# A change to a kernel

A Trainium2 kernel in raw Bass. Each change is traced through the code before it is run; then its result is given, and at the end why.

## The inputs

From the reference program:

~~~python
D_MODEL = 1024
BATCH = 1
SEQ = 512
DEPTH = 1
DEC_BATCH = 1
DEC_SEQ = 2048
PAST_LEN = 128
MIX_WIDTH = D_MODEL
FOURIER_WIDTH = D_MODEL // 2
N_FOURIER_GROUPS = 4
FOURIER_GROUP = FOURIER_WIDTH // N_FOURIER_GROUPS
HEAD_DIM = 64
N_HEADS = (MIX_WIDTH - FOURIER_WIDTH) // HEAD_DIM
N_KV_HEADS = 2
Q_PER_KV = N_HEADS // N_KV_HEADS
ATTN_WIDTH = N_HEADS * HEAD_DIM
KV_WIDTH = N_KV_HEADS * HEAD_DIM
IN_WIDTH = FOURIER_WIDTH + ATTN_WIDTH + 2 * KV_WIDTH
WINDOW = 128
BLOCK = 128
D_FF = 4 * D_MODEL
LN_EPS = 1e-5
DEEPNORM_ALPHA = (2.0 * DEPTH) ** 0.25
DEEPNORM_BETA = (8.0 * DEPTH) ** -0.25
NEG_BIG = -1e30
kernel_name = 'hymba_fnet_swa_alibi_deepnorm_encoder'
_drawn_inputs = setup_inputs
def setup_inputs(seed: int = 0) -> dict:
    key = jax.random.key(seed)
    ks = jax.random.split(key, 16)
    f32 = jnp.float32
    nrm = lambda k, shape, s: jax.random.normal(k, shape, f32) * s
    return {
        'x_prompt': nrm(ks[0], (BATCH, SEQ, D_MODEL), 1.0),
        'x_sample': nrm(ks[1], (DEC_BATCH, DEC_SEQ, D_MODEL), 1.0),
        'ln_emb_g': 1.0 + nrm(ks[2], (D_MODEL,), 0.02),
        'ln_emb_b': nrm(ks[3], (D_MODEL,), 0.02),
        'w_in': nrm(ks[4], (DEPTH, D_MODEL, IN_WIDTH), D_MODEL ** -0.5),
        'w_fourier': nrm(ks[5], (DEPTH, N_FOURIER_GROUPS, FOURIER_GROUP, FOURIER_GROUP), FOURIER_GROUP ** -0.5),
        'sink_logits': nrm(ks[6], (DEPTH, N_HEADS), 0.5),
        'w_out': nrm(ks[7], (DEPTH, MIX_WIDTH, D_MODEL), DEEPNORM_BETA * MIX_WIDTH ** -0.5),
        'ln_mix_g': 1.0 + nrm(ks[8], (DEPTH, D_MODEL), 0.02),
        'ln_mix_b': nrm(ks[9], (DEPTH, D_MODEL), 0.02),
        'w_ff1': nrm(ks[10], (DEPTH, D_MODEL, D_FF), D_MODEL ** -0.5),
        'w_ff2': nrm(ks[11], (DEPTH, D_FF, D_MODEL), DEEPNORM_BETA * D_FF ** -0.5),
        'ln_ffn_g': 1.0 + nrm(ks[12], (DEPTH, D_MODEL), 0.02),
        'ln_ffn_b': nrm(ks[13], (DEPTH, D_MODEL), 0.02),
    }
def setup_inputs(seed=0):
    import zlib
    import numpy as np
    out = dict(_drawn_inputs(seed))
    spreads = {}
    factors = {'ln_emb_b': 2.796,
     'sink_logits': 8.0,
     'ln_mix_g': 7.653,
     'ln_mix_b': 7.287,
     'ln_ffn_g': 8.284,
     'ln_ffn_b': 7.924}
    for name, (base, spread) in spreads.items():
        noise = np.random.default_rng([zlib.crc32(name.encode()), seed]).standard_normal(out[name].shape)
        drawn = base * np.exp(spread * noise) if base else spread * noise
        out[name] = __import__('jax').numpy.asarray(drawn.astype(out[name].dtype))
    for name, factor in factors.items():
        out[name] = (out[name] * factor).astype(out[name].dtype)
    return out
~~~

## The kernel

This version passes the check below. Parts that the changes do not touch are left out, as marked.

~~~python
import itertools
import math
from contextlib import ExitStack
import numpy as np
import concourse.bass as bass
from concourse import mybir
F32 = mybir.dt.float32
F32R = mybir.dt.float32r
ACT = mybir.ActivationFunctionType
ALU = mybir.AluOpType
P = 128
D = 1024
KT = D // P
SEQS = ((0, 512), (512, 2048))
TOK = sum(s for _, s in SEQS)
GRP = 512
NG = TOK // GRP
# ... lines 18 to 71 left out
def embed_project(nc, held, x, ln_g, ln_b, w_in, ident, ident_d, xn_d, proj_d, w2_d, t_d, w1_d, ws_d, load_mixing, load_first_unit):
    FC = 3 * P
    REST = IN_W - FC
    with ExitStack() as ctx:
# ... lines 76 to 114 left out
        def _(sp):
# ... lines 116 to 138 left out
            def load_up(p):
                sp.wait_ge(t_st[p], 2 * (NG - 1) * 16 + 16)
                sp.dma_start(quad[:, p, :, :], w1_d[p * P:(p + 1) * P, :].rearrange("p (b c) -> p b c", b=4)
                             ).then_inc(quad_ld[p], 16)
            def store_up(p):
                sp.wait_ge(quad_done, 4 * (NG - 1) + p + 1)
# ... lines 145 to 175 left out
            with sp.Fori(0, NG - 1) as g:
                body(g, True)
            body(NG - 1, False)
            for s in range(2):
                sp.wait_ge(t_st[s], 16 * (2 * (NG - 1) + 3))
            for j in range(TPG):
                sp.wait_ge(xn_st[j], 16 * (NG + 1))
            for s in range(4):
                sp.wait_ge(stage_st[s], 16 * (uses(s) * NG + 1))
        @block.gpsimd
        def _(pool):
# ... lines 187 to 208 left out
            with pool.Fori(1, NG) as g:
# ... lines 210 to 212 left out
        def _(dve):
# ... lines 214 to 259 left out
            def up_sums(p):
                b = quad[:, p, :, :]
                dve.wait_ge(quad_ld[p], 16 * (2 * (NG - 1) + 1))
# ... lines 263 to 281 left out
            with dve.Fori(1, NG) as g:
# ... lines 283 to 292 left out
        def _(act):
# ... lines 294 to 323 left out
            with act.Fori(1, NG) as g:
                body(g, False)
        @block.tensor
        def _(pe):
# ... lines 328 to 360 left out
            with pe.Fori(1, NG) as g:
# ... lines 362 to 703 left out
def attend(nc, held, bias_d, ident, operands, load_queries, heads_d, load_w_out, load_first_heads):
# ... lines 705 to 708 left out
    with ExitStack() as ctx:
# ... lines 710 to 731 left out
        k_rounded, k_split = al.sem("k_rounded"), al.sem("k_split")
# ... lines 733 to 736 left out
        pt_done, p_t_done = al.sem("pt_done"), al.sem("p_t_done")
        pv_done, sink_arg, sink_exp = al.sem("pv_done"), al.sem("sink_arg"), al.sem("sink_exp")
        o_nrm_done = al.sem("o_nrm_done")
        tr_done, ot_done, ot_st = al.sem("tr_done"), al.sem("ot_done"), al.sems("ot_st", 2)
        block = al.block()
        FIRST, MID, LAST = (1, 2), (0, 1, 2), (0, 1)
        firsts = [t // P for t, _ in SEQS]
        lasts = [(t + s) // P - 1 for t, s in SEQS]
        def window(b):
            return FIRST if b in firsts else LAST if b in lasts else MID
        def blocks(eng, body):
            b = 0
            while b < NB:
                run = 0
                while b and b + run + 1 < NB and window(b + run) == MID and window(b + run + 1) == MID:
                    run += 1
                if run >= 4:
                    pairs = run // 2
                    with eng.Fori(0, pairs) as i:
                        for j in range(2):
                            body(i * 2 + (b + j), (b + j) % 2, MID, MID)
                    b += 2 * pairs
                else:
                    body(b, b % 2, window(b), window(b + 1) if b + 1 < NB else None)
                    b += 1
        def wait(eng, sem, count):
            if not isinstance(count, int) or count > 0:
                eng.wait_ge(sem, count)
        def at(stage, b, s, h, kbs, nxt):
            h += AHEAD[stage]
            if h >= NH:
                return (b + 1, 1 - s, h - NH, nxt) if nxt else None
            return (b, s, h, kbs) if h >= 0 else None
        def steps(eng, step, before):
            for h in range(-AHEAD["scores"], 0):
                step(0, 0, h, window(0), window(1))
            def body(b, s, kbs, nxt):
                for h in range(NH):
                    before(b, s, h, nxt)
                    step(b, s, h, kbs, nxt)
            blocks(eng, body)
        def v_bank(i):
            return pt[:, i, :] if i < 3 else sc[:, i - 3, :]
        def turned_v(i):
            return v_bank(i).rearrange("p (b v d) -> p b v d", v=NKV, d=HD)
        passed, passed_pool, passed_dve = al.sem("passed"), al.sem("passed_pool"), al.sem("passed_dve")
        heads_v = heads_d[FOUR:, :].rearrange("(k p) t -> p k t", p=P)
        @block.sync
        def _(sp):
            sp.dma_start(bias[:], bias_d).then_inc(bias_in, 16)
            load_w_out(sp)
            def store(b, s, kbs, nxt):
                sp.wait_ge(ot_done, b + 1)
                sp.sem_inc(passed, 1)
                sp.dma_start(heads_v[:, :, bass.ds(b * P, P)], ot[:, s, :, :]).then_inc(ot_st[s], 16)
            blocks(sp, store)
            for s in range(2):
                sp.wait_ge(ot_st[s], 16 * (NB // 2))
        @block.gpsimd
        def _(pool):
            def load_q(b, s):
                wait(pool, q_split, b - 1)
                load_queries(pool, b, s)
            def round_q(b, s):
                wait(pool, sc_done, (b - 1) * NH)
                pool.sem_inc(passed_pool, 1)
                pool.wait_ge(q_ld[s], (b - s) * 16 + 32)
                pool.sem_inc(passed_pool, 1)
                pool.tensor_copy(qs[:, s, :, :], q_raw[:, s, :, :]).then_inc(q_rounded, 1)
            round_q(0, 0)
            round_q(1, 1)
            def body(b, s, kbs, nxt):
                if not isinstance(b, int) or b + 2 < NB:
                    load_q(b + 2, s)
                if not isinstance(b, int) or b + 2 < NB:
                    round_q(b + 2, s)
            blocks(pool, body)
            pool.wait_ge(ot_st[0], 16 * 3)
            load_first_heads(pool)
        @block.vector
# ... lines 817 to 827 stand in the diff
                                  ALU.subtract).then_inc(q_split, 1)
            def add_bias(b, s, h, kbs):
                w = len(kbs) * P
                wait(dve, pt_done, b * NH + h - 3)
                dve.wait_ge(sc_done, b * NH + h + 1)
                dve.sem_inc(passed_dve, 1)
                dve.tensor_tensor_reduce(prob[:, h % 4, 0:w], sc[:, h % 2, 0:w],
                                         bias[:, h, kbs[0] * P:kbs[0] * P + w], 1.0, neg_sink[:, h:h + 1],
                                         ALU.add, ALU.min, nmax[:, s, h:h + 1]).then_inc(biased, 1)
            def denominators(b, s):
                dve.wait_ge(sink_exp, b + 1)
                dve.tensor_tensor(den[:, s, :], esum[:, s, :], esink[:, s, :], ALU.add)
                dve.drain()
                dve.reciprocal(rden[:, s, :], den[:, s, :])
                dve.drain()
            def normalise(b, s):
                wait(dve, tr_done, b - 1)
                dve.wait_ge(pv_done, b * NH + NH)
                dve.tensor_tensor(o_nrm[:, s, :, :], pv[:, s, :, :],
                                  rden[:, s, :].unsqueeze(2).to_broadcast([P, NH, HD]), ALU.mult
                                  ).then_inc(o_nrm_done, 1)
            def sink_minus_max(b, s):
                dve.drain()
                dve.tensor_tensor(esink[:, s, :], nmax[:, s, :], neg_sink[:], ALU.subtract
                                  ).then_inc(sink_arg, 1)
            def step(b, s, h, kbs, nxt):
                if (now := at("bias", b, s, h, kbs, nxt)):
                    add_bias(*now)
            def before(b, s, h, nxt):
# ... lines 857 to 862 stand in the diff
                    sink_minus_max(b, s)
                if h == 5:
                    denominators(b, s)
            dve.drain()
            dve.wait_ge(bias_in, 16)
            rest_q(0, 0)
            steps(dve, step, before)
# ... lines 870 to 879 stand in the diff
            def exponentials(b, s, h, kbs):
                w = len(kbs) * P
                act.wait_ge(biased, b * NH + h + 1)
                act.activation(prob[:, h % 4, 0:w], prob[:, h % 4, 0:w], ACT.Exp, bias=nmax[:, s, h:h + 1],
                               scale=-1.0, accum_out=esum[:, s, h:h + 1]).then_inc(exp_done, 1)
            def high_p(b, s, h, kbs):
                w = len(kbs) * P
                wait(act, pv_done, b * NH + h - 3)
                act.wait_ge(pt_done, b * NH + h + 1)
                act.copy(p_t[:, h % 4, 0:w], pt[:, PT_BANK[h], 0:w]).then_inc(p_t_done, 1)
            def sinks(b, s):
                act.wait_ge(sink_arg, b + 1)
                act.activation(esink[:, s, :], esink[:, s, :], ACT.Exp).then_inc(sink_exp, 1)
            def outputs(b, s):
                act.wait_ge(tr_done, b + 1)
                wait(act, ot_st[s], (b - s) * 8)
                act.copy(ot[:, s, :, :], tr[:]).then_inc(ot_done, 1)
            def step(b, s, h, kbs, nxt):
                for stage, work in (("exp", exponentials), ("high", high_p)):
                    if (now := at(stage, b, s, h, kbs, nxt)):
# ... lines 900 to 905 stand in the diff
                    outputs(b - 1, 1 - s)
            steps(act, step, before)
            outputs(NB - 1, (NB - 1) % 2)
        @block.tensor
        def _(pe):
            def scores(b, s, h, kbs):
                w = len(kbs) * P
# ... lines 913 to 918 stand in the diff
                          ).then_inc(sc_done, 1)
            def turn(b, s, h, kbs):
                wait(pe, p_t_done, b * NH + (h - PT_BACK[h] + 1))
                pe.wait_ge(exp_done, b * NH + h + 1)
                for i in range(len(kbs)):
                    mm = pe.transpose(pt[:, PT_BANK[h], i * P:(i + 1) * P], prob[:, h % 4, i * P:(i + 1) * P],
                                      ident[:])
                mm.then_inc(pt_done, 1)
            def values(b, s, h, kbs):
                if h == 0:
                    wait(pe, o_nrm_done, b - 1)
                pe.wait_ge(p_t_done, b * NH + h + 1)
                for i, kb_ in enumerate(kbs):
                    mm = pe.matmul(pv[:, s, h, :], p_t[:, h % 4, i * P:(i + 1) * P],
                                   v_rows[:, bass.ds(b + (kb_ - 1), 1), h // QPK, :], start=i == 0,
                                   stop=i == len(kbs) - 1)
                mm.then_inc(pv_done, 1)
            def outputs(b, s):
                wait(pe, ot_done, b)
                pe.wait_ge(o_nrm_done, b + 1)
                flat = o_nrm[:, s, :, :].rearrange("p h d -> p (h d)")
                for i in range(4):
                    mm = pe.transpose(tr[:, i, :], flat[:, i * P:(i + 1) * P], ident[:])
                mm.then_inc(tr_done, 1)
            pe.wait_ge(v_ld, 16)
            for i in range(NG):
                for j in range(TPG):
                    tok = slice((i * TPG + j) * P, (i * TPG + j + 1) * P)
# ... lines 947 to 953 stand in the diff
                    if (now := at(stage, b, s, h, kbs, nxt)):
                        work(*now)
            def before(b, s, h, nxt):
                if h == 5 and not (isinstance(b, int) and b == 0):
                    outputs(b - 1, 1 - s)
            steps(pe, step, before)
            outputs(NB - 1, (NB - 1) % 2)
def shape_constants():
    out = {"ident": np.eye(P, dtype=np.float32)}
    turn = 2 * np.pi * (np.outer(np.arange(P), np.arange(P)) % P) / P
    out["chan"] = np.stack([np.cos(turn), np.sin(turn)], axis=1).astype(np.float64) / math.sqrt(P)
    for i, (_, n) in enumerate(SEQS):
        q = n // 4
        s = np.arange(1, q + 1)[:, None]
        even, odd = 2 * np.arange(q + 2)[None, :], 2 * np.arange(q)[None, :] + 1
        half_row = np.where(s == q, 0.5, 1.0) / math.sqrt(n)
        def arg(t):
            return 2 * np.pi * (s * t % n) / n
        out[f"table{i}"] = np.concatenate([np.cos(arg(even)) * (even <= n // 2), np.sin(arg(odd)), np.cos(arg(odd)),
                                           np.sin(arg(even[:, :q]))], 1) * half_row
    rel = np.arange(3 * P)[None, :] - P - np.arange(P)[:, None]
    slope = 2.0 ** (-8.0 * (np.arange(NH) + 1) / NH)
    dist = np.abs(rel)
    out["bias"] = np.where(dist[:, None, :] <= P, slope[None, :, None] * dist[:, None, :], BIG)
    return {k: v.astype(np.float32) for k, v in out.items()}
def mix_rows(n):
    g, q, half = pair_of(n // 2)[0], pair_of(n // 2)[1], n % 2
    tok0 = UP_GROUPS[g][0] + half * UP_GROUPS[g][1] + q * P
    return slice(tok0, tok0 + P)
def mix_out(nc, held, xn_d, heads_d, ln_g, ln_b, ident, place, place2, w_ld, x1_d, xb_d, first_tiles, load_x_first,
            load_w_first):
    with ExitStack() as ctx:
        al = Phase(nc, ctx, "d", held)
        gain, shift, b12 = place2[:, 0:D], place2[:, D:2 * D], place2[:, 2 * D:2 * D + 4 * P]
        yg = place2[:, 2 * D + 4 * P:4 * D + 4 * P].rearrange("p (s c) -> p s c", s=2)
        eps = al.sb("eps", [P, 1])
        mhalf = al.sb("mhalf", [P, 1])
        w_hi = al.sb("w_hi", [P, KT, D], F32R)
        w_lo = al.sb("w_lo", [P, KT, D], F32R)
        h_raw, xn, h_ld, xn_ld = first_tiles
        h_hi = al.sb("h_hi", [P, 2, KT, P], F32R)
        h_lo = al.sb("h_lo", [P, 2, KT, P], F32R)
        y = al.sb("y", [P, 2, D])
        x1 = al.sb("x1", [P, 2, D])
        mixed = place[:, 0:2 * 7 * 4 * P].rearrange("p (s j c) -> p s j c", s=2, j=7)
        stats = al.sb("stats", [P, 2, 2, 6])
        mv = al.sb("mv", [P, 2, 2])
        var_eps = al.sb("var_eps", [P, 2])
        rstd = al.sb("rstd", [P, 2])
        mix = al.ps("mix", [P, 2, 2, 512])
        turn = al.ps("turn", [P, 2, 2, 512])
        const_in, const_set = al.sem("const_in"), al.sem("const_set")
        w_hi_done, w_split = al.sem("w_hi_done"), al.sem("w_split")
        h_hi_done, h_split = al.sem("h_hi_done"), al.sem("h_split")
        mix_done, y_done = al.sem("mix_done"), al.sem("y_done")
        stats_done, var_done, rstd_done = al.sem("stats_done"), al.sem("var_done"), al.sem("rstd_done")
        x1_done, x1_st = al.sem("x1_done"), al.sems("x1_st", 2)
        turned, quarters_done, mixed_done = al.sem("turned"), al.sem("quarters_done"), al.sem("mixed_done")
        mixed_st = al.sems("mixed_st", 2)
        heads_v = heads_d.rearrange("(k p) t -> p k t", p=P)
        w_raw = [place[:, k * D:(k + 1) * D] for k in range(KT)]
        block = al.block()
        @block.sync
        def _(sp):
            sp.dma_start(gain, ln_g.partition_broadcast(P)).then_inc(const_in, 16)
            sp.dma_start(shift, ln_b.partition_broadcast(P)).then_inc(const_in, 16)
            for n in range(NT):
                sp.wait_ge(x1_done, n + 1)
                sp.dma_start(x1_d[mix_rows(n), :], x1[:, n % 2, :]).then_inc(x1_st[n % 2], 16)
                if n % 2 and n > 2:
                    q = n // 2 - 1
                    sp.wait_ge(mixed_done, q + 1)
                    sp.dma_start(xb_d[q], mixed[:, q % 2, :, :]).then_inc(mixed_st[q % 2], 16)
                if n == 13:
                    load_w_first(sp)
            sp.wait_ge(mixed_done, NT // 2)
            sp.dma_start(xb_d[NT // 2 - 1], mixed[:, (NT // 2 - 1) % 2, :, :]).then_inc(mixed_st[(NT // 2 - 1) % 2], 16)
            for s in range(2):
                sp.wait_ge(x1_st[s], 16 * (NT // 2))
                sp.wait_ge(mixed_st[s], 16 * (NT // 4))
# ... lines 1034 to 1183 left out
def mlp_up(nc, held, xb_d, w1_d, ws_d, h_d, first, h_st, h_sum_st, load_down):
# ... lines 1185 to 1188 left out
    with ExitStack() as ctx:
# ... lines 1190 to 1231 left out
        def _(sp):
# ... lines 1233 to 1255 left out
            def body(g, p, s, start, end):
# ... lines 1257 to 1265 left out
                if not end:
                    if not (g == LAST and isinstance(p, int) and p == NP - 2):
                        load_w(n + 2, s, 0 if isinstance(p, int) and p == NP - 2 else p + 2)
# ... lines 1269 to 1295 left out
        def _(dve):
# ... lines 1297 to 1337 left out
            def body(g, p, s, start, end):
# ... lines 1339 to 1354 left out
                if g == 0 and not start and not end:
                    w_sums(n + 1, 1 - s, isinstance(p, int) and p == 1)
# ... lines 1357 to 1391 left out
        def _(act):
# ... lines 1393 to 1398 left out
            def wa_high_sum(g, n, s):
                if g:
                    act.wait_ge(w_sum_ld, (n - NP) * 16 + 48)
                elif isinstance(n, int) and n < 2:
# ... lines 1403 to 1762 left out
def build(nc, d, s, y):
    held = []
    with ExitStack() as ctx:
# ... lines 1766 to 1773 left out
        k_ld = [nc.alloc_semaphore(f"c_k_ld{g}") for g in range(NG)]
# ... lines 1775 to 1785 left out
        with ExitStack() as stages:
            q_ld = [nc.alloc_semaphore(f"c_q_ld{slot}") for slot in range(2)]
            q_view = s["proj"][FOUR:KROW, :].rearrange("(h d) t -> d h t", d=HD)
            def load_keys_values(sp):
                for g in range(NG):
# ... lines 1791 to 1878 left out
~~~

## The check

Each version is built for the chip and then run in the instruction-level simulator with its race detector on. The run must end, and the outputs must be finite and agree with the reference within bounds. A version can fail by a data race, a semaphore race, a deadlock, NaN or inf, wrong values, a read of memory that it has not written, or a refusal by the build. The simulator fills memory that was never written with NaN and refuses most reads of bytes that still belong to an earlier tile.

## Change 1, to the kernel above

~~~diff
--- before.py
+++ after.py
@@ -817,11 +817,12 @@
         def _(dve):
             dve.wait_ge(snk_in, 16)
             dve.tensor_scalar(neg_sink[:], snk[:], -1.0, None, ALU.mult)
-            for g in range(NG):
+            def k_rest(g):
                 tok = slice(g * GRP, (g + 1) * GRP)
                 dve.wait_ge(k_rounded, g + 1)
                 dve.tensor_tensor(kb[:, :, tok], k_raw[:, :, tok], ka[:, :, tok].bitcast(F32), ALU.subtract
                                   ).then_inc(k_split, 1)
+            k_rest(0)
             def rest_q(b, s):
                 dve.wait_ge(q_rounded, b + 1)
                 dve.tensor_tensor(qs[HD:P, s, :, :], q_raw[HD:P, s, :, :], qs[HD:P, s, :, :].bitcast(F32),
@@ -857,6 +858,8 @@
                 later = not (isinstance(b, int) and b == 0)
                 if h == 0 and nxt:
                     rest_q(b + 1, 1 - s)
+                if not later and h % 2 == 0:
+                    k_rest(h // 2 + 1)
                 if h == 1 and later:
                     normalise(b - 1, 1 - s)
                 if h == 3:
@@ -870,10 +873,11 @@
             normalise(NB - 1, (NB - 1) % 2)
         @block.scalar
         def _(act):
-            for g in range(NG):
+            def k_high(g):
                 tok = slice(g * GRP, (g + 1) * GRP)
                 act.wait_ge(k_ld[g], 32)
                 act.copy(ka[:, :, tok], k_raw[:, :, tok]).then_inc(k_rounded, 1)
+            k_high(0)
             for i in range(NG):
                 act.wait_ge(v_turned, i + 1)
                 act.copy(v_rows[:, i * TPG:(i + 1) * TPG, :, :], turned_v(i)).then_inc(v_done, 1)
@@ -900,6 +904,8 @@
                         work(*now)
             def before(b, s, h, nxt):
                 later = not (isinstance(b, int) and b == 0)
+                if not later and h % 2 == 0:
+                    k_high(h // 2 + 1)
                 if h == 4:
                     sinks(b, s)
                 if h == 6 and later:
@@ -913,6 +919,7 @@
                 wait(pe, biased, b * NH + h - 1)
                 if h == 0:
                     pe.wait_ge(q_split, b + 1)
+                    pe.wait_ge(k_split, 2 if not isinstance(b, int) else NG if b else 1)
                 out, keys = sc[:, h % 2, 0:w], bass.ds((b + (kbs[0] - 1)) * P, w)
                 pe.matmul(out, qs[:, s, h, :], kb[:, h // QPK, keys], start=True, stop=False)
                 pe.matmul(out, qs[:, s, h, :], ka[:, h // QPK, keys], start=False, stop=True
@@ -947,7 +954,6 @@
                     mm = pe.transpose(v_bank(i)[:, j * P:(j + 1) * P], vt_raw[:, tok], ident[:])
                 mm.then_inc(v_turned, 1)
             keep_busy(pe, tr[:].rearrange("p i t -> p (i t)"), ident[:], vt_raw[:, 0:512], 3)
-            pe.wait_ge(k_split, NG)
             pe.wait_ge(v_done, NG)
             def step(b, s, h, kbs, nxt):
                 for stage, work in (("scores", scores), ("turn", turn), ("values", values)):
~~~

### Trace

1. The hunks in order.
- DVE setup: the loop over `NG` groups that writes `kb` and raises `k_split` becomes `k_rest(g)`. Only `k_rest(0)` stays in front.
- DVE `before`: in block 0, at even h, `k_rest(h // 2 + 1)` is added.
- ACT setup: the loop writing `ka` and raising `k_rounded` becomes `k_high(g)`, with only `k_high(0)` in front.
- ACT `before`: `k_high(h // 2 + 1)` is added in block 0 at even h.
- PE `scores`: at h == 0 a wait on `k_split` is added: 2 for a register b, `NG` for a nonzero integer b, 1 for b = 0.
- PE setup: `pe.wait_ge(k_split, NG)` is removed.

2. Coverage of groups. `TOK` is 2560, so `NG` is 5 and `NB` is 20. In block 0, h = 0, 2, 4, 6 gives groups 1, 2, 3, 4. With group 0 in front, each group is made once on each engine. The slices are `GRP` = 512 tokens and end at 2560. Engines and operands are unchanged. Closed.

3. Do the first scores read unwritten keys? `window(0)` is `FIRST` = (1, 2), so `keys` starts at (0 + 0) * 128 and spans 256 tokens, all in group 0. The wait of 1 covers `k_rest(0)`, which itself waits on `k_rounded` 1, so `ka` and `kb` are both ready. Closed by `NG if b else 1`.

4. Which values does the new wait take later? `blocks` gives integers for b = 0 to 4, a loop from 5 through 16, then 17, 18, 19. Block 1 is reached by `at` from the integer block 0 as `(b + 1, ...)`, so b is 1 and an integer. Its head 0 waits for `k_split` >= 5. The loop's value of 2 would be weak by itself, but PE has already passed 5 at block 1 and the count never falls. No coverage hole there.

5. Can `k_split` reach 5 before DVE needs block 1's scores? `k_rest(4)` sits in `before(0, s, 6, nxt)`, and `steps` runs `before` and then `step` for each h. Thus DVE must first finish `step` for h = 0 to 5. Each does `add_bias` for head h + `AHEAD["bias"]`. The table `AHEAD` is among lines left out, so its size must come from printed lines.

6. A bound from `sink_minus_max`. It is called at h == 3 and reads `nmax[:, s, :]`, all 8 heads of block b. Only `add_bias` writes that, one column `nmax[:, s, h:h + 1]` a head. For the passing kernel, head 7 of block 0 must therefore have been issued on DVE by the end of `step` at h = 2. So 2 + `AHEAD["bias"]` >= 7, and the lead is at least 5. A smaller lead would leave never-written columns in the first read.

7. DVE run by hand with lead 5.
- Setup: `k_rest(0)`; `k_split` = 1. Lead-in steps handle heads 0 to 4 of block 0.
- h = 0: `k_rest(1)`, count 2, then head 5.
- h = 1: head 6.
- h = 2: `k_rest(2)`, count 3, then head 7.
- h = 3: `sink_minus_max`, then `add_bias(1, 1, 0, ...)`, which does `dve.wait_ge(sc_done, b * NH + h + 1)`, that is 9.

The ninth increment of `sc_done` comes from `scores(1, 1, 0, ...)`. PE stops there at `k_split` >= 5 while the count is 3. The missing increments are `k_rest(3)` at h = 4 and `k_rest(4)` at h = 6, both behind the blocked DVE wait. The cycle is closed.

8. Does another lead escape? With 6, block 1 head 0 is met at h = 2, count 3. With 7, it is met at h = 1, count 2. A lead of 8 meets it at h = 0, again with at most 2. Larger leads meet it earlier still. Each falls short of 5. The overview page of the Trainium skill says each engine has its own instruction stream and meets others only through semaphores, so no other engine can supply these increments: `k_split` is raised only in `k_rest`.

9. ACT. `k_high(4)` stands at h = 6. `exponentials` needs `biased` from DVE, so ACT also stalls once DVE stops at block 1. It does not supply `k_split` and cannot break the cycle. `v_rows` copies still wait on `v_turned`, and PE still waits on `v_done`; removing the old `k_split` wait leaves that ordering whole.

10. Weighing. The key slices read in block 0 are covered, and no uncovered access is met earlier in the changed lines. The fault is the wait for all five groups at block 1: PE waits on DVE's later `k_rest` calls, while DVE waits on PE's ninth `sc_done`. It holds on every schedule and for every lead the passing code permits. The forecast is a deadlock during block 0, before any wrong value can reach an output.

Verdict before the run: it deadlocks (chance of passing: 3 in 100).

### Result

The version deadlocked.

~~~text
DeadlockException: Deadlock detected!
simulate(): machine quiescent with 14 timeline(s) still parked — deadlock:
  Core 0: PE waits for DVE, DVE waits for PE.
  The program has branches, so an instruction said to be still to come may never run.
  Core 0: PE is stuck at I-3896 (Matmult, kernel.py:924): c_k_split (Sem128) is 3 and must be >= 5. DVE I-2796 (TensorTensor, kernel.py:823) would add 1, but comes 3 instructions after I-2793, where DVE is stuck; 1 more instruction would add to it.
  Core 0: DVE is stuck at I-2793 (EventSemaphore, just before kernel.py:835): c_sc_done (Sem133) is 8 and must be >= 9. PE I-3897 (Matmult, kernel.py:925) would add 1, but comes 1 instruction after I-3896, where PE is stuck; 71 more instructions would add to it.
  Core 0: SP is stuck at I-2569 (EventSemaphore, just before kernel.py:791): c_ot_done (Sem143) is 0 and must b
~~~

## Trying a fix

Steps 5 and 7 found this fault: PE, at block 1 head 0, holds `c_k_split` 3 against 5, and DVE holds `c_sc_done` 8 against 9. Block 1 reads group 0 only, so the repair moves the wait for `NG` to block 2.

~~~diff
--- before.py
+++ after.py
@@ -920,5 +920,5 @@
                 if h == 0:
                     pe.wait_ge(q_split, b + 1)
-                    pe.wait_ge(k_split, 2 if not isinstance(b, int) else NG if b else 1)
+                    pe.wait_ge(k_split, 2 if not isinstance(b, int) else NG if b > 1 else 1)
                 out, keys = sc[:, h % 2, 0:w], bass.ds((b + (kbs[0] - 1)) * P, w)
                 pe.matmul(out, qs[:, s, h, :], kb[:, h // QPK, keys], start=True, stop=False)
~~~

Block 1 reads key blocks 0 to 2, tokens below 384, which count 1 covers. Block 2 already waits for `q_split` 3, raised by `rest_q(2, ...)` in DVE's block 1, behind every `k_rest`; waiting for 5 there adds no blocking. PE passes 5 before group 1 is read at block 4. The remaining risk is the untried ACT and DVE order at h = 4 and 6, resting on left-out leads; it looks small. Chance of passing: 90 in 100.

The patched version passed the check.

The run confirms that the build completes and the check passes with block 1 asking for 1, so the feared order at h = 4 and 6 did not block; the patched version was not run on a chip. The patch cures the fault and keeps the whole spreading of groups 1 to 4 through block 0. At block 2 the wait for `NG` adds no order, since `q_split` 3 already implies it.

## Why change 1 failed

The deciding rule comes from the code and the message: each engine's next increment lies behind its own blocked wait. Before the change, `pe.wait_ge(k_split, NG)` stood ahead of PE's steps, and DVE raised all five counts in its setup, waiting for no scores. The Trainium skill's page on debugging hangs names unsatisfiable semaphore waits as a cause of hangs, so a chip would hang too; not run.

The trace in hindsight. The forecast was right. Step 7 decided it, and its case of lead 5 is the one that the run met. Step 6 replaced the left-out `AHEAD` table by a lower bound taken from `sink_minus_max`, and step 8 covered larger leads. The result settles that doubt at 5: the next increment comes 3 instructions after the stuck wait, which fits the call at h = 4. With a lead of 6 the stop would be at h = 2, and the `sink_minus_max` and `add_bias` of h = 3 would also come before the next `k_rest`. The patched version passed with the wait for `NG` moved to block 2.

To carry over. When setup work is spread into a software-pipelined loop, compare each new wait's count with what the producing engine has issued before its own run-ahead stage needs work that lies behind that wait. That count, or a wait that the engine has already passed, must cover the groups which that block's keys read; the count may be larger, as at block 2 here, where the producer reaches it without needing anything behind the wait.
